# A change to a kernel

A Trainium2 kernel in Tile. Each change is traced through the code before it is run; then its result is given, and at the end why.

## The inputs

From the reference program:

~~~python
D_MODEL = 1024
BATCH = 1
SEQ = 1024
DEPTH = 1
ROPE_THETA = 10000.0
EPS = 1e-6
Q_BLOCK = 128
MLA_HEADS = 4
MLA_Q_RANK = 256
MLA_KV_RANK = 256
MLA_NOPE_DIM = 128
MLA_ROPE_DIM = 64
MLA_V_DIM = 128
DIFF_HEADS = 4
DIFF_QK_DIM = 64
DIFF_V_DIM = 2 * DIFF_QK_DIM
MIX_WIDTH = MLA_HEADS * MLA_V_DIM + DIFF_HEADS * DIFF_V_DIM
IN_SPLITS = (MLA_Q_RANK, MLA_KV_RANK, MLA_ROPE_DIM,
             DIFF_HEADS * 2 * DIFF_QK_DIM, DIFF_HEADS * 2 * DIFF_QK_DIM, DIFF_HEADS * DIFF_V_DIM)
IN_COLS = sum(IN_SPLITS)
N_GROUPS = 4
EXPERTS_PER_GROUP = 8
N_EXPERTS = N_GROUPS * EXPERTS_PER_GROUP
TOP_K = 2
D_EXPERT = 512
MOE_BLOCK = 128
CHUNK = 64
N_MIXERS = 2
CONV_WIDTH = 3
N_HEADS = 16
HEAD_DIM = D_MODEL // N_HEADS
LEFT_CHUNKS = 8
BAND = (LEFT_CHUNKS + 1) * CHUNK
MAX_REL_DIST = 256
N_REL = 2 * MAX_REL_DIST + 1
D_FF = (((8 * D_MODEL + 2) // 3 + 255) // 256) * 256
N_CONV_LAYERS = (DEPTH + N_MIXERS - 1) // N_MIXERS
N_ATTN_LAYERS = DEPTH // N_MIXERS
N_ADA = 6
def setup_inputs(seed=0):
    out = dict(first_inputs(seed))
    for name, value in second_inputs(seed + 1).items():
        if name != "x":
            out[name + "_2"] = value
    return out
def setup_inputs(seed=0):
    import zlib
    import numpy as np
    out = dict(_drawn_inputs(seed))
    spreads = {}
    factors = {'norm1_g': 8.0,
     'q_a_norm_g': 8.0,
     'w_q_up': 2.856,
     'kv_a_norm_g': 8.0,
     'lambda_q1': 8.0,
     'lambda_k1': 2.744,
     'lambda_q2': 200.0,
     'lambda_k2': 2.971,
     'subln_g': 8.0,
     'norm2_g': 4.373,
     'b_router_group': 8.0,
     'b_router_expert': 8.0,
     'norm_gains_2': 3.707}
    for name, (base, spread) in spreads.items():
        noise = np.random.default_rng([zlib.crc32(name.encode()), seed]).standard_normal(out[name].shape)
        drawn = base * np.exp(spread * noise) if base else spread * noise
        out[name] = __import__('jax').numpy.asarray(drawn.astype(out[name].dtype))
    for name, factor in factors.items():
        out[name] = (out[name] * factor).astype(out[name].dtype)
    return out
~~~

## The kernel

This version passes the check below. Parts that the changes do not touch are left out, as marked.

~~~python
import math
from contextlib import ExitStack
import numpy as np
import concourse.bass as bass
import concourse.tile as tile
from concourse import mybir
from concourse.masks import make_identity
from concourse._compat import with_exitstack
F32 = mybir.dt.float32
F32R = mybir.dt.float32r
BF16 = mybir.dt.bfloat16
I32 = mybir.dt.int32
U32 = mybir.dt.uint32
AF = mybir.ActivationFunctionType
OP = mybir.AluOpType
AX = mybir.AxisListType
PSUM = bass.MemoryType.PSUM
P = 128
S = 1024
D = 1024
NT = S // P
KD = D // P
EPS = 1e-6
MH = 4
DH = 4
NE = 32
DE = 512
CAP = 96
FF = 2816
# ... lines 30 to 35 left out
V_QG, V_KVG, V_SUB = 192, 194, 196
NV = 197
@with_exitstack
def block_kernel(ctx: ExitStack, tc: tile.TileContext, a, out, dbg=None, upto=99):
    nc = tc.nc
    pe, act, dve, pool, sp = nc.tensor, nc.scalar, nc.vector, nc.gpsimd, nc.sync
    def spool(name, bufs=1, st=None, **kw):
        return (st or ctx).enter_context(tc.tile_pool(name=name, bufs=bufs, reuse_waits="tile", **kw))
    const = spool("const")
# ... lines 45 to 50 left out
    def p2(name):
        return banks["pool"].tile([P, 1024], F32, name=name, tag="p2", bufs=banks["p2"])
# ... lines 53 to 58 left out
    def f32(t):
        return t.bitcast(F32)
# ... lines 61 to 70 left out
    iot = const.tile([P, P], F32, name="iot")
    fill = const.tile([P, 32], F32, name="fill")
    pool.memset(fill, 0.0)
    pool.iota(iot, pattern=[[1, P]], base=0, channel_multiplier=0, allow_small_or_imprecise_dtypes=True)
# ... lines 75 to 113 left out
        for hf in range(2):
# ... lines 115 to 118 left out
    def colv(name, n=8):
        return const.tile([P, n], F32, name=name)
# ... lines 121 to 141 left out
    def ada_finish(acc, which, h):
# ... lines 143 to 146 left out
        c0 = which * 48 + h * 4
# ... lines 148 to 158 left out
    x1_d = scratch("x1_d", S, D)
    h2_d = scratch("h2_d", S, D)
    ys_d = scratch("ys_d", NE * CAP + 1, D)
# ... lines 162 to 176 left out
        for hf in range(2):
# ... lines 178 to 183 left out
    def wload(src, shape, name="w", tag="wraw"):
        raw = wsp.tile(shape, F32, name=name + "raw", tag=tag)
        sp.dma_start(raw, src)
        return raw
    def wunit(src, shape, name="w", eng=None):
        return wsplit(wload(src, shape, name), name, eng)
    def wsplit(raw, name="w", eng=None):
        shape = list(raw.shape)
        hi = wsp.tile(shape, F32R, name=name + "hi", tag="whi")
        lo = wsp.tile(shape, F32R, name=name + "lo", tag="wlo")
        split(hi, lo, raw, eng)
        return hi, lo
# ... lines 196 to 206 left out
    sp.dma_start(lamv, bass.AP(tensor=a["lams"].tensor, offset=a["lams"].offset, ap=[[0, P], [64, 4], [1, 64]]))
# ... lines 208 to 223 left out
    for n_, k_, ty in (("whi", 3, F32R), ("wlo", 3, F32R)):
# ... lines 225 to 229 left out
        for c0, m in segs:
# ... lines 231 to 250 left out
        return pA.tile([P, S], dt, name=name, tag="hl", bufs=KD + 1)
# ... lines 252 to 278 left out
    def ada_sum(pms, acc, half):
# ... lines 280 to 288 left out
        hs = slice(half * 4, half * 4 + 4)
# ... lines 290 to 308 left out
    def h_feat(k):
        hlo[k] = h_slot("hlo", F32R)
        n_ = 2 if k % 4 == 0 else 1
# ... lines 312 to 358 left out
    def ct_chunk(t, pz, hi, lo):
        junk = pA.tile([P, 256], F32, name="cj", tag="rtmp", bufs=2)
# ... lines 361 to 387 left out
        for hf in range(2):
# ... lines 389 to 394 left out
        for hl in range(2):
# ... lines 396 to 411 left out
        for hl in range(2):
# ... lines 413 to 419 left out
    def kv_up(raw):
        kw = upsplit(raw, V_KVG)
# ... lines 422 to 479 left out
    for i, (kind, c) in enumerate(chunks):
# ... lines 481 to 496 left out
        for t in range(NT):
# ... lines 498 to 509 left out
            else:
                cx = pA.tile([P, 320], F32, name="cx", tag="cx", bufs=2)
                n_ = 320 if kind == "cq" else 256
# ... lines 513 to 521 left out
        for hl, st in enumerate((hi, lo)):
# ... lines 523 to 539 left out
    wsp = spool("wsp", 2, side="right")
    st_r = ctx.enter_context(ExitStack())
    pR = spool("pR", 4, st_r, side="right")
# ... lines 543 to 546 left out
    psum_phase(st2, p2=2, pa=2, pb=2)
    NB = 7
    def opt(name, src, pl=None, tag="op", bufs=NB):
# ... lines 550 to 554 left out
    def load_q(kind, h, qp, q=None):
        if q is None:
# ... lines 557 to 563 left out
    def scores(passes):
        ps = p2("ps")
        for hf in range(2):
            cs = slice(hf * 512, (hf + 1) * 512)
            for i, (l, r) in enumerate(passes):
                pe.matmul(ps[:, cs], lhsT=l, rhs=r[:, cs], start=(i == 0), stop=(i == len(passes) - 1))
        return ps
    def exps(ps, name, l):
        nm = small.tile([P, 1], F32, name="nmx", tag="nmx")
        dve.reduce_max(nm, ps, axis=AX.X, negate=True)
# ... lines 574 to 576 left out
    def pT_tiles():
        return [wsp.tile([P, NT, 256], F32R, name="pt" + tag, tag=tag) for tag in ("whi", "wraw")]
    pt0 = [pT_tiles()]
    class Pair:
# ... lines 581 to 584 left out
        def a(self, j):
            q, kk = self.q, sets[self.kind, self.h][0]
            js = slice(j * P, (j + 1) * P)
# ... lines 588 to 596 left out
            else:
                es, ls_ = [], []
                for m in range(2):
                    ps = scores([(q[:, 2 * m + i, js], kk[m]) for i in range(2)])
                    l = small.tile([P, 1], F32, name="l%d" % m, tag="l%d" % m)
                    es.append(exps(ps, "ed", l))
                    ls_.append(l)
# ... lines 604 to 615 left out
        def b(self, j):
            if j == 0:
                self.ph, self.pl = pt0.pop() if pt0 else pT_tiles()
            e = self.e[j]
            js = slice(j * P, (j + 1) * P)
            for hf in range(2):
# ... lines 622 to 626 left out
                ks = slice(hf * 4, hf * 4 + 4)
                split(self.ph[:, ks, js], self.pl[:, ks, js], ptv)
        def c(self):
            po = pa("po")
            vh, vl = (v.rearrange("p (t d) -> p t d", d=P) for v in sets[self.kind, self.h][1])
            for k in range(NT):
                mm3(po[:, 0:256], vh[:, k, :], vl[:, k, :], self.ph[:, k, :], self.pl[:, k, :], k == 0, k == NT - 1)
# ... lines 634 to 657 left out
            act.copy(rb, po[:, 256:512])
            dst = oT[self.qp][:, self.kind * MH + self.h, :]
            if self.kind == 0:
                dve.tensor_tensor(out=dst, in0=po[:, 0:256], in1=rb, op=OP.mult)
            else:
                dve.scalar_tensor_tensor(out=dst, in0=po[:, 0:256], scalar=g8, in1=rb, op0=OP.mult, op1=OP.mult)
# ... lines 664 to 669 left out
    def proj_load(wv, half, tag="wraw"):
        return [wload(wv[:, :, half * 512 + c * 256: half * 512 + (c + 1) * 256], [P, KD, 256], "wp", tag)
# ... lines 672 to 679 left out
    qq = wsp.tile([P, 2, 4, 256], F32R, name="qq", tag="wlo")
    k0 = opt("k0", dk_d[0], wsp, "wlo", 2)
# ... lines 682 to 689 left out
    oT = [pR.tile([P, MH + DH, 256], F32, name="oT", tag="rraw") for _ in range(4)]
    LAG = 2
    done = None
    for u in range(2 * n + LAG + 1):
# ... lines 694 to 700 left out
        if u == 2 * n - 8:
            g1row = pO.tile([P, D], F32, name="g1row")
            for hf in range(2):
# ... lines 704 to 707 left out
                act.copy(g1row[:, hf * 512:(hf + 1) * 512], pt)
# ... lines 709 to 713 left out
        if done is not None:
# ... lines 715 to 721 left out
    if dbg is not None and upto == 2:
        sp.dma_start(dbg["oT"].rearrange("h p s -> p h s"), oT)
        return
    st2.close()
    st_m = ctx.enter_context(ExitStack())
    PM = 5
    pM = spool("pM", PM, st_m)
    st3 = ctx.enter_context(ExitStack())
    pC = spool("pC", 1, st3)
    psum_phase(st3, pt=2, p2=2, pb=1, pc=1)
    def mod_row(pl, name, col):
        r = pl.tile([P, D], F32, name=name)
        bcast_row(r, col)
        return r
    cnt = const.tile([P, NE], F32, name="cnt")
    pool.memset(cnt, 0.0)
    sp.dma_start(ys_d[NE * CAP:NE * CAP + 1, :].rearrange("o (p f) -> (o p) f", p=NE), cnt[0:NE, :])
    tbl = const.tile([P, 2, NE], F32, name="tbl")
    pool.memset(tbl, 0.0)
    eid = const.tile([P, NT, 2], F32, name="eid")
    rank = const.tile([P, NT, 2], F32, name="rank")
    wgt = const.tile([P, NT, 2], F32, name="wgt")
    def o_split(t):
        oh = pC.tile([P, KD, P], F32R, name="oh", tag="oh", bufs=2)
        ol = pC.tile([P, KD, P], F32R, name="ol", tag="ol", bufs=2)
        split(oh, ol, oT[t // 2][:, :, t % 2 * P:(t % 2 + 1) * P])
        return oh, ol
    os_ = [o_split(0), o_split(1)]
    def wq(name, dt=F32):
        return pC.tile([P, 4, 256], dt, name=name, tag="wq", bufs=5)
    for c in (2, 3):
        wo_raw.append([wq("wqraw"), wq("wqraw")])
# ... lines 754 to 759 left out
    xr_ = {}
    def x_load(t):
        xr_[t] = pC.tile([P, D], F32, name="xr", tag="xr", bufs=3)
        sp.dma_start(xr_[t], a["x"][t * P:(t + 1) * P, :])
# ... lines 764 to 772 left out
    def wo_unit(c):
        if c < 3:
            tags = ("whi", "wraw") if c < 2 else ("wlo", "wlo")
            h8, l8 = (wsp.tile([P, KD, 256], F32R, name="wp", tag=tg) for tg in tags)
        hi, lo = [], []
        for q in range(2):
            ks = slice(q * 4, q * 4 + 4)
# ... lines 780 to 786 left out
        wo_u.append((hi, lo))
    def proj_mm(oh, ol, units, ps, c0=0):
        for c, (hi, lo) in enumerate(units):
            for k in range(KD):
                mm3(ps[:, (c0 + c) * 256:(c0 + c + 1) * 256], oh[:, k, :], ol[:, k, :], hi[k], lo[k],
# ... lines 792 to 796 left out
    def router_setup():
        pl = pc("sr")
        for k in range(KD):
            pe.matmul(pl[:, 0:40], lhsT=modv[:, 24 + k:25 + k].to_broadcast([P, P]), rhs=wr[:, k, :],
                      start=(k == 0), stop=(k == KD - 1))
        dve.tensor_tensor(out=br, in0=pl[:, 0:40], in1=br, op=OP.add)
        for k in range(KD):
            pool.tensor_scalar(wra[:, k, :], wr[:, k, :], ac2[:, k:k + 1], None, op0=OP.mult)
    def router(t, xT, r):
        pl = pc("lgt")
        for k in range(KD):
            pe.matmul(pl[:, 0:40], lhsT=xT[:, k, :], rhs=wra[:, k, :], start=(k == 0), stop=(k == KD - 1))
        sm = lambda n, sh, dt=F32: pC.tile([P] + sh, dt, name=n, tag=n, bufs=2)
        lg = sm("lg", [40])
        dve.scalar_tensor_tensor(out=lg, in0=pl[:, 0:40], scalar=r, in1=br, op0=OP.mult, op1=OP.add)
# ... lines 812 to 816 left out
        dve.tensor_scalar(pen, iot[:, 0:4], gi, -1e30, op0=OP.not_equal, op1=OP.mult)
# ... lines 818 to 824 left out
        dve.tensor_copy(eid[:, t, :], j8[:, 0:2])
        ohe, ohr = sm("ohe", [2, NE]), sm("ohr", [2, P])
        for k in range(2):
            dve.tensor_scalar(ohe[:, k, :], iot[:, 0:NE], eid[:, t, k:k + 1], None, op0=OP.is_equal)
        mb = sm("mb", [NE], BF16)
        dve.tensor_tensor(out=mb, in0=ohe[:, 0, :], in1=ohe[:, 1, :], op=OP.add)
        pr = pb("prk")
        pe.matmul(pr[:, 0:NE], lhsT=ltri, rhs=mb, start=True, stop=True)
        pe.matmul(pr[:, NE:2 * NE], lhsT=onesb, rhs=mb, start=True, stop=True)
        gx, ge, gs = sm("gx", [5]), sm("ge", [5]), sm("gs", [1])
        dve.tensor_tensor(out=gx[:, 4:5], in0=e8[:, 1:2], in1=e8[:, 0:1], op=OP.subtract)
        dve.tensor_scalar(gx[:, 0:4], lg[:, 0:4], m8[:, 0:1], None, op0=OP.subtract)
        act.activation(ge, gx, AF.Exp)
        rk = sm("rk", [NE])
        dve.tensor_tensor(out=rk, in0=pr[:, 0:NE], in1=cnt, op=OP.add)
        jk = sm("jk", [NE])
        for k in range(2):
            dve.scalar_tensor_tensor(out=jk, in0=rk, scalar=1.0, in1=ohe[:, k, :], op0=OP.mult, op1=OP.mult,
                                     accum_out=rank[:, t, k:k + 1])
            dve.tensor_scalar(ohr[:, k, :], iot, rank[:, t, k:k + 1], None, op0=OP.is_equal)
        dve.reduce_sum(gs, ge[:, 0:4], axis=AX.X)
# ... lines 846 to 848 left out
        ev = sm("ev", [2, 2, NE])
        for k in range(2):
            for i, v in enumerate((tokv[:, t:t + 1], wgt[:, t, k:k + 1])):
                dve.tensor_scalar(ev[:, k, i, :], ohe[:, k, :], v, None, op0=OP.mult)
        pt = pb("ptb")
        for k in range(2):
            pe.matmul(pt[:, 0:2 * NE], lhsT=ohr[:, k, :], rhs=ev[:, k].rearrange("p a b -> p (a b)"),
                      start=(k == 0), stop=(k == 1))
        dve.tensor_tensor(out=tbl, in0=tbl, in1=pt[:, 0:2 * NE].rearrange("p (a b) -> p a b", b=NE), op=OP.add)
        dve.tensor_tensor(out=cnt, in0=pr[:, NE:2 * NE], in1=cnt, op=OP.add)
    def x1_tile(t, pm):
        ts = slice(t * P, (t + 1) * P)
        x1 = xr_.pop(t)
        for hf in range(2):
            hs = slice(hf * 512, (hf + 1) * 512)
            dve.tensor_tensor(out=x1[:, hs], in0=pm[:, hs], in1=x1[:, hs], op=OP.add)
        if t + 2 < NT:
            x_load(t + 2)
        (act if t == NT - 1 else sp).dma_start(x1_d[ts, :], x1)
        xT = pC.tile([P, KD, P], F32, name="x1T", tag="x1T", bufs=1)
        for hf in range(2):
# ... lines 870 to 873 left out
            (dve.tensor_copy if hf else act.copy)(xT[:, hf * 4:hf * 4 + 4, :], pt.rearrange("p (k n) -> p k n", n=P))
# ... lines 875 to 881 left out
        (act if t == NT - 1 else sp).dma_start(h2_d[ts, :], h2)
    for c in range(2):
        wo_unit(c)
    pms = [p2("pm0"), p2("pm1")]
# ... lines 886 to 895 left out
    for t in range(2, NT):
        oo = o_split(t)
        pm = p2("pm")
        proj_mm(*oo, wo_u, pm)
        x1_tile(t, pm)
    idxg = const.tile([P, NE], I32, name="idxg")
    dve.tensor_scalar(idxg, tbl[:, 0], 4096.0, None, op0=OP.add)
    cmax = const.tile([P, 1], F32, name="cmax")
    dve.reduce_max(cmax, cnt, axis=AX.X)
    cmaxi = const.tile([P, 1], I32, name="cmaxi")
    wsl = tbl[:, 1]
    idxy = const.tile([P, NT, 2], I32, name="idxy")
    iy, io_ = (const.tile([P, NT, 2], F32, name=n_) for n_ in ("iy", "io"))
    dve.scalar_tensor_tensor(out=iy, in0=eid, scalar=float(CAP), in1=rank, op0=OP.mult, op1=OP.add)
# ... lines 910 to 915 stand in the diff
        for nm, src in (("idxg", idxg), ("idxs", idxs), ("wsl", wsl), ("cnt", cnt), ("modv", modv)):
            sp.dma_start(dbg[nm], src)
        return
    st3.close()
# ... lines 920 to 925 stand in the diff
    u_r = a["w_expert_up"].rearrange("e (k p) f -> e p k f", p=P)
    d_r = a["w_expert_down"].rearrange("e (k p) f -> e p k f", p=P)
    XG = 3
    for n_, k_, ty in (("draw", 3, F32), ("whi", 1, F32R)):
        pD.tile([P, 4, DE], ty, name=n_, tag=n_, bufs=k_)
    xg = [pD.tile([P, D], F32, name=f"xg{i}", bufs=1) for i in range(XG)]
    for t_ in xg:
        pool.memset(t_, 0.0)
    HN = 3
    junkx = pD.tile([P, 1], F32, name="junkx", bufs=1)
    uc = [0]
# ... lines 937 to 943 stand in the diff
        uc[0] += 1
# ... lines 945 to 951 stand in the diff
        hi = (wsp if i % 3 < 2 else pD).tile(shape, F32R, name="mhi", tag="whi", bufs=2 if i % 3 < 2 else 1)
        for h in range(2 if i == NU - 1 else 1):
            m = slice(h * shape[1] // 2, (h + 1) * shape[1] // 2) if i == NU - 1 else slice(0, shape[1])
            act.copy(hi[:, m], raw[:, m])
        lo = wsp.tile(shape, F32R, name="mlo", tag="wlo")
        for h in range(2):
            m = slice(h * shape[1] // 2, (h + 1) * shape[1] // 2)
            eng = pool if i < 2 or i == NU - 1 else dve
            eng.tensor_tensor(out=lo[:, m], in0=raw[:, m], in1=f32(hi[:, m]), op=OP.subtract)
        return hi, lo
    def gather(e):
        pool.indirect_dma_start(out=xg[e % XG][:CAP], out_offset=None, in_=h2f,
                                in_offset=bass.IndirectOffsetOnAxis(ap=idxg[:CAP, e:e + 1], axis=0),
                                bounds_check=S - 1, oob_is_err=False)
    def x_t(e):
        xh = pD.tile([P, KD, CAP], F32R, name="xh", tag="xh")
        xl = pD.tile([P, KD, CAP], F32R, name="xl", tag="xl")
        for hf in range(2):
            pt = pb("xT")
            for j in range(4):
                c = (hf * 4 + j) * P
                pe.transpose(pt[:, j * CAP:(j + 1) * CAP], xg[e % XG][:CAP, c:c + P], ident[:CAP, :CAP])
            ptv = pt[:, 0:4 * CAP].rearrange("p (k n) -> p k n", n=CAP)
            ks = slice(hf * 4, hf * 4 + 4)
            act.copy(xh[:, ks], ptv)
            dve.tensor_tensor(out=xl[:, ks], in0=ptv, in1=f32(xh[:, ks]), op=OP.subtract)
        return xh, xl
    def gate_up(e, xt, qs=(0, 1), ps=None):
        xh, xl = xt
        if ps is None:
            ps = p2("gu")
        for q in qs:
            for i, src in enumerate((g_r, u_r)):
                hi, lo = munit(src[e, :, q * 4:q * 4 + 4, :], [P, 4, DE])
                for k in range(4):
                    kk = q * 4 + k
                    mm3(ps[:CAP, i * 512:(i + 1) * 512], xh[:, kk, :], xl[:, kk, :], hi[:, k, :], lo[:, k, :],
                        kk == 0, kk == 7)
        return ps
    def act_s(e, ps):
        sg = pD.tile([P, DE], F32, name="sg", tag="sg", bufs=1)
        sg = sg[:CAP]
        act.activation(sg, ps[:CAP, 0:512], AF.Silu)
        dve.tensor_tensor(out=sg, in0=sg, in1=ps[:CAP, 512:1024], op=OP.mult)
        return sg
    def act_t(e, sg):
        pt = pb("aT")
        for j in range(4):
            pe.transpose(pt[:, j * CAP:(j + 1) * CAP], sg[:, j * P:(j + 1) * P], ident[:CAP, :CAP])
        ah = pD.tile([P, 4, CAP], F32R, name="ah", tag="ah", bufs=1)
# ... lines 1002 to 1012 stand in the diff
                    hs = slice(hf * 512, (hf + 1) * 512)
                    mm3(py[hf][:CAP], ah[:, kk, :], al[:, kk, :], hi[:, k, hs], lo[:, k, hs], kk == 0, kk == 3)
        y = pD.tile([P, D], F32, name="ysb", tag="ysb", bufs=3)[:CAP]
        for hf in range(2):
# ... lines 1017 to 1023 stand in the diff
    gu = gate_up(0, xts[0])
    xts[1] = x_t(1)
    g2row = pD.tile([P, D], F32, name="g2row", bufs=1)
    for hf in range(2):
        pt = pa("g2r")
        for j in range(4):
            pe.transpose(pt[:, j * P:(j + 1) * P], modv[:, 40 + hf * 4 + j:41 + hf * 4 + j].to_broadcast([P, P]), ident)
        act.copy(g2row[:, hf * 512:(hf + 1) * 512], pt)
    for e in range(NE):
        if XG <= e + 2 < NE:
            gather(e + 2)
        sg = act_s(e, gu)
        if e == 1:
            zr = pD.tile([P, 1], F32, name="zr", bufs=1)
            dve.tensor_scalar(zr[0:1], sg[0:1, 0:1], 3e38, 0.0, op0=OP.is_gt, op1=OP.mult)
            dve.tensor_tensor(out=cmaxi[0:1], in0=cmax[0:1], in1=zr[0:1], op=OP.add)
        if e + 1 < NE:
            gu = gate_up(e + 1, xts[e + 1], (0,))
        at = act_t(e, sg)
        if e + 1 < NE:
            gate_up(e + 1, xts[e + 1], (1,), gu)
        if e + 2 < NE:
            xts[e + 2] = x_t(e + 2)
        down(e, at)
    st4.close()
    st_m.close()
    XB = 24
    def overflow():
        stc = ExitStack()
        cp = spool("cold", 1, stc)
        psum_phase(stc, p2=1, pa=2, pb=2)
        def ct(name, sh, dt=F32):
            return cp.tile([P] + sh, dt, name=name)
        nx, tmp = ct("nx", [NE]), ct("ctmp", [NE])
        dve.tensor_scalar(nx, cnt, float(CAP), None, op0=OP.is_gt)
        for j in range(2, S // CAP + 1):
            dve.tensor_scalar(tmp, cnt, float(CAP * j), None, op0=OP.is_gt)
            dve.tensor_tensor(out=nx, in0=nx, in1=tmp, op=OP.add)
        cum = nx
        for i in range(5):
            sh = 1 << i
            nxt = ct(f"cum{i}", [NE])
            dve.tensor_copy(nxt, cum)
            dve.tensor_tensor(out=nxt[:, sh:], in0=cum[:, sh:], in1=cum[:, :NE - sh], op=OP.add)
            cum = nxt
        first = ct("xfirst", [NE])
        dve.tensor_tensor(out=first, in0=cum, in1=nx, op=OP.subtract)
        ntot = ct("ntot", [1], I32)
        dve.tensor_copy(ntot, cum[:, NE - 1:NE])
        be = ct("be", [XB])
        for x in range(XB):
            dve.tensor_scalar(tmp, cum, float(x), None, op0=OP.is_le)
            dve.reduce_sum(be[:, x:x + 1], tmp, axis=AX.X)
        dve.tensor_scalar(be, be, float(NE - 1), None, op0=OP.min)
        blk, t2 = ct("blk", [NT, 2]), ct("t2", [NT, 2])
        dve.tensor_scalar(blk, rank, float(CAP), None, op0=OP.is_ge)
        for j in range(2, S // CAP + 1):
            dve.tensor_scalar(t2, rank, float(CAP * j), None, op0=OP.is_ge)
            dve.tensor_tensor(out=blk, in0=blk, in1=t2, op=OP.add)
        pos = ct("pos", [NT, 2])
        dve.scalar_tensor_tensor(out=pos, in0=blk, scalar=-float(CAP), in1=rank, op0=OP.mult, op1=OP.add)
        xid = ct("xid", [NT, 2])
        oh = ct("ohx", [NE])
        for t in range(NT):
            for k in range(2):
                dve.tensor_scalar(oh, iot[:, 0:NE], eid[:, t, k:k + 1], None, op0=OP.is_equal)
                dve.tensor_tensor(out=oh, in0=oh, in1=first, op=OP.mult)
                dve.reduce_sum(xid[:, t, k:k + 1], oh, axis=AX.X)
# ... lines 1092 to 1097 left out
        for t in range(NT):
            for k in range(2):
                dve.tensor_scalar(ohp, iot, pos[:, t, k:k + 1], None, op0=OP.is_equal)
                dve.tensor_scalar(vals[:, 1, :], iot[:, 0:XB], xid[:, t, k:k + 1], None, op0=OP.is_equal)
                dve.tensor_scalar(vals[:, 0, :], vals[:, 1, :], tokv[:, t:t + 1], None, op0=OP.mult)
                dve.tensor_scalar(vals[:, 2, :], vals[:, 1, :], wgt[:, t, k:k + 1], None, op0=OP.mult)
                dve.tensor_scalar(vals[:, 1, :], vals[:, 1, :], float(k), None, op0=OP.mult)
                pe.matmul(ptab[:, 0:3 * XB], lhsT=ohp, rhs=vals.rearrange("p a b -> p (a b)"),
                          start=(t == 0 and k == 0), stop=(t == NT - 1 and k == 1))
# ... lines 1107 to 1109 left out
        for hf in range(2):
# ... lines 1111 to 1114 left out
            act.copy(grow[:, hf * 512:(hf + 1) * 512], pt)
        zero = ct("cy", [D])
        dve.memset(zero, 0.0)
        for t in range(2 * NT):
# ... lines 1119 to 1122 left out
        with tc.For_i(0, nreg, 1):
            sel, pick = ct("sel", [XB]), ct("pick", [4])
            junk = ct("sjunk", [XB])
            dve.tensor_scalar(sel, iot[:, 0:XB], ctr, None, op0=OP.is_equal)
            for i, src in enumerate((xtab[:, 0, :], xtab[:, 1, :], xtab[:, 2, :], be)):
                dve.tensor_tensor(out=junk, in0=src, in1=sel, op=OP.mult)
                dve.reduce_sum(pick[:, i:i + 1], junk, axis=AX.X)
            dve.tensor_scalar(ctr, ctr, 1.0, None, op0=OP.add)
            gi, si, ei = ct("xgi", [1], I32), ct("xsi", [1], I32), ct("xei", [1], I32)
# ... lines 1132 to 1136 left out
            ereg = nc.sync.value_load(ei[0:1, 0:1], min_val=0, max_val=NE - 1)
            xc = ct("xc", [D])
            pool.memset(xc, 0.0)
            pool.indirect_dma_start(out=xc, out_offset=None, in_=h2_d,
                                    in_offset=bass.IndirectOffsetOnAxis(ap=gi[:, 0:1], axis=0),
                                    bounds_check=S - 1, oob_is_err=False)
            xT_ = ct("xcT", [KD, P])
            for hf in range(2):
# ... lines 1145 to 1148 left out
                act.copy(xT_[:, hf * 4:hf * 4 + 4, :], pt.rearrange("p (k n) -> p k n", n=P))
            ps = p2("cgu")
            for i, src in enumerate((a["w_expert_gate"], a["w_expert_up"])):
                wv = src[bass.ds(ereg, 1), :, :].rearrange("e (k p) f -> p (e k) f", p=P)
                w_ = ct("cw%d" % i, [KD, DE])
# ... lines 1154 to 1164 left out
            act.copy(aT, pt.rearrange("p (k n) -> p k n", n=P))
            w_ = cp.tile([P, 4, D], F32, name="cw2", tag="cw0")
            sp.dma_start(w_, a["w_expert_down"][bass.ds(ereg, 1), :, :].rearrange("e (k p) f -> p (e k) f", p=P))
            yc = ct("cy", [D])
            for hf in range(2):
                hs = slice(hf * 512, (hf + 1) * 512)
                py = pa("cy")
                for k in range(4):
                    pe.matmul(py, lhsT=aT[:, k, :], rhs=w_[:, k, hs], start=(k == 0), stop=(k == 3))
                dve.scalar_tensor_tensor(out=yc[:, hs], in0=py, scalar=pick[:, 2:3], in1=grow[:, hs],
                                         op0=OP.mult, op1=OP.mult)
            pool.indirect_dma_start(out=yo_d, out_offset=bass.IndirectOffsetOnAxis(ap=si[:, 0:1], axis=0),
                                    in_=yc, in_offset=None, bounds_check=2 * S - 1, oob_is_err=False)
        for t in range(NT):
            if t < len(xr_):
                xo = xr_[t]
            else:
                xo = ct("grow", [D])
                sp.dma_start(xo, x1_d[t * P:(t + 1) * P, :])
            for k in range(2):
                yo = ct(("cy", "xc")[k], [D])
                sp.dma_start(yo, yo_d[k * S + t * P:k * S + (t + 1) * P, :])
                dve.tensor_tensor(out=xo, in0=xo, in1=yo, op=OP.add)
            if t >= len(xr_):
                sp.dma_start(x1_d[t * P:(t + 1) * P, :], xo)
# ... lines 1190 to 1213 stand in the diff
    if dbg is not None and upto == 4:
        sp.dma_start(dbg["ys"], ys_d)
        return
    st_h = ctx.enter_context(ExitStack())
    pH = spool("pH", 1, st_h)
    st_ps = ctx.enter_context(ExitStack())
    psum_phase(st_ps, pt=2, p2=3)
    def mcol(name, sc0, gofs):
# ... lines 1222 to 1227 left out
        dve.tensor_tensor(out=c, in0=modv[:, g0:g0 + 8], in1=vec[:, gofs:gofs + 8], op=OP.mult)
        return c
    bcast_row(fnrow, vec[:, V_FN:V_FN + 8])
    act.activation(small.tile([P, 1], F32, name="sqt"), fnrow[:, 0:1], AF.Sqrt, scale=0.0)
    am_c = mcol("am_c", 56, V_NG)
    bcast_row(amrow, am_c)
    pt = ptb("smT")
    pe.transpose(pt[0:KD, 0:P], modv[:, 48:56], ident)
# ... lines 1236 to 1242 stand in the diff
        sq = pl.tile([P, width], F32, name="sqj", tag="sqj", bufs=1)
        ss = small.tile([P, 1], F32, name="sst", tag="sst")
        act.activation(sq, src, AF.Square, accum_out=ss)
        return ss
# ... lines 1247 to 1291 stand in the diff
        dve.scalar_tensor_tensor(out=v[:, 1:2], in0=ss[:, 1:2], scalar=-0.5 / D, in1=ss[:, 0:1],
                                 op0=OP.mult, op1=OP.add)
        r = small.tile([P, 2], F32, name="cn_r", tag="cnr")
        act.activation(r, v, AF.Sqrt, scale=-2.0)
        dve.reciprocal(r, r)
        for i in (1, 0):
            y, e = r[:, i:i + 1], small.tile([P, 1], F32, name="cn_e", tag="ne1")
            dve.scalar_tensor_tensor(out=e, in0=y, scalar=v[:, i:i + 1], in1=y, op0=OP.mult, op1=OP.mult)
            dve.scalar_tensor_tensor(out=y, in0=e, scalar=1.5, in1=y, op0=OP.add, op1=OP.mult)
        if t == NT - 1:
            dve.tensor_tensor(out=r[:, 0:1], in0=r[:, 0:1], in1=gate[:, 0:1], op=OP.mult)
        if t < 2:
            dg = const.tile([P, P], F32, name="diag", tag="diag", bufs=2)
            dve.tensor_scalar(dg, ident, r[:, 1:2], None, op0=OP.mult)
            for hf in range(2):
                pt = ptb("hT")
                ks = slice(hf * 4, hf * 4 + 4)
                rs = sel8[:, ks].rearrange("c k n -> c (k n)")
                pe.matmul(pt, lhsT=smh, rhs=rs, start=True, stop=False)
                pe.matmul(pt, lhsT=sml, rhs=rs, start=False, stop=False)
                for j in range(4):
                    c = (hf * 4 + j) * P
                    pe.matmul(pt[:, j * P:(j + 1) * P], lhsT=x2[:, c:c + P], rhs=dg, start=False, stop=j == 3)
                split(hh[:, ks, ts], hl[:, ks, ts], pt.rearrange("p (k n) -> p k n", n=P))
        else:
            h_rows(t, xa, r[:, 1:2], amrow, smrow, x2, hh, hl, pool if t<7 else dve)
# ... lines 1318 to 1323 stand in the diff
        return pY.tile([P, *sh], dt, name="s_" + tag, tag=tag)
    cc, adt, uu, sw = slot("cc", 2, S), slot("st", 4, 512), slot("uu", 2, S), slot("sw", 4, 4, P)
    st6 = ctx.enter_context(ExitStack())
    pF = spool("pF", 1, st6)
    def feat_acc(ps, hi, lo, j, n0, n):
        cs, ns = slice(j * P, (j + 1) * P), slice(n0, n0 + n)
        for k in range(KD):
            mm3(ps[:, ns], hi[:, k, cs], lo[:, k, cs], hh[:, k, ns], hl[:, k, ns], k == 0, k == KD - 1)
    def feat_mm(hi, lo, j):
        ps = p2("fm")
        ada_step(3)
        for hf in range(2):
            feat_acc(ps, hi, lo, j, hf * 512, 512)
        return ps
    H = 512
    def wino_b(pl):
        hq = lambda k, c: [x[:, k * 4:k * 4 + 4, c * H:(c + 1) * H] for x in (hh, hl)]
        b = {"11": hq(0, 0), "21": hq(1, 0), "12": hq(0, 1), "22": hq(1, 1), "T4": hq(0, 1)}
        for i in (1, 2, 3):
            b[f"T{i}"] = [pl.tile([P, 4, H], F32R, name=f"t{i}{x}", tag=f"t{i}{x}") for x in "hl"]
        return b
    def wino_tmp(pl):
        return [pl.tile([P, H], F32, name=n_, tag=n_) for n_ in ("p1c", "u2", "u3")]
    def wino_t(b, pl, t4, e3=None):
        def sub(eng, dst, x, y):
            eng.tensor_tensor(out=dst, in0=x, in1=y, op=OP.subtract)
        for q in range(4):
            cs = slice(q * P, (q + 1) * P)
            v = lambda n_: [f32(y[:, :, cs]) for y in b[n_]]
            t1, t2, t3 = (x.rearrange("p (k n) -> p k n", n=P) for x in wino_tmp(pl))
            t4q = t4[:, :, cs]
            def put_t(eng, n_, src):
                act.copy(b[n_][0][:, :, cs], src)
                sub(eng, b[n_][1][:, :, cs], src, f32(b[n_][0][:, :, cs]))
# ... lines 1358 to 1369 left out
    def wino_t4(b, t4):
        for q in range(4):
            cs = slice(q * P, (q + 1) * P)
            split(b["T4"][0][:, :, cs], b["T4"][1][:, :, cs], t4[:, :, cs])
    def w_sums(sw, raw):
# ... lines 1375 to 1377 left out
        pool.tensor_tensor(out=sw[:, 1], in0=a11, in1=a21, op=OP.subtract)
        pool.tensor_tensor(out=sw[:, 2], in0=sw[:, 0], in1=a11, op=OP.subtract)
        pool.tensor_tensor(out=sw[:, 3], in0=a12, in1=sw[:, 2], op=OP.subtract)
    def w_pair(name):
        return [wsp.tile([P, 4, 4, P], F32R, name=name + x, tag="w" + x) for x in ("hi", "lo")]
# ... lines 1383 to 1392 left out
    def wino(units, load, sw, b, pl, handle, last=None):
# ... lines 1394 to 1396 left out
        for i, u in enumerate(units):
# ... lines 1398 to 1403 left out
            dst, fin, end = handle(u)
            p1c, u2, u3 = wino_tmp(pl)
            def prod(w, j, n_):
                ps = pb("wm")
                ada_step(1 + (j == 0))
                for k in range(4):
                    mm3(ps, w[0][:, j, k, :], w[1][:, j, k, :], b[n_][0][:, k, :], b[n_][1][:, k, :], k == 0, k == 3)
# ... lines 1411 to 1413 left out
            act.copy(p1c, prod(w1, 0, "11"))
# ... lines 1415 to 1417 left out
            add(dst(1), ps, u2)
            add(dst(3), ps, u3)
# ... lines 1420 to 1422 left out
            add(dst(0), prod(w2, 0, "21"), p1c)
            fin(0)
            add(dst(2), prod(w2, 1, "T4"), u3)
            fin(2)
            add(dst(1), prod(w2, 2, "22"), dst(1))
# ... lines 1428 to 1431 left out
    def ada_conv():
        wv = a["ada_w_2"].rearrange("(k p) n -> p k n", p=P)
        steps = [(h, k) for h in range(4, 12) for k in range(KD)]
        def load(n_):
            if n_ < len(steps):
                h, k = steps[n_]
                sp.dma_start(adt[:, n_ % 3, :], wv[:, k, h * 512:(h + 1) * 512])
        load(0)
        load(1)
        for n_, (h, k) in enumerate(steps):
            load(n_ + 2)
            raw = adt[:, n_ % 3, :]
# ... lines 1444 to 1455 left out
    cg[0] = const.tile([P, 16], F32, name="cact3", tag="gate2")
# ... lines 1457 to 1464 left out
    pss = {x: p2("fm") for x in ((0, 0), (0, 1), (1, 0))}
    for n0 in range(0, S, 256):
        for (i, j), ps in pss.items():
            feat_acc(ps, *first_u[i], j, n0, 256)
    for j in range(2):
        act.copy(cc[:, j], pss[0, j])
    bw = wino_b(pF)
    t4 = adt
    for j in range(2):
        ps = pss.get((1, j)) or feat_mm(*first_u[1], j)
# ... lines 1475 to 1484 left out
    for j in range(2):
        act.copy(cc[:, j], feat_mm(*nu, j))
# ... lines 1487 to 1489 left out
    def c_handle(u):
        i, jp = u
        blk = lambda x: (lambda n_: x[:, n_ // 2, n_ % 2 * H:n_ % 2 * H + H])
        cb, ub = blk(cc), blk(uu)
        def fin(n_):
            if i == 2:
                (pool if n_ > 1 else dve).tensor_tensor(out=ub(n_), in0=ub(n_), in1=cb(n_), op=OP.mult)
            elif i == 0:
                (pool if n_ > 1 else dve).tensor_tensor(out=cb(n_), in0=ub(n_), in1=cb(n_), op=OP.mult)
# ... lines 1499 to 1526 left out
    for n_, (hf, kp) in enumerate((hf, kp) for hf in range(2) for kp in range(4)):
        ks, ts = slice(kp * 2, kp * 2 + 2), slice(hf * 512, (hf + 1) * 512)
        if kp < 3:
            y_ = yr[:, (3 * hf + kp) % 2]
# ... lines 1531 to 1534 left out
    hh, hl = h2h, h2l
# ... lines 1536 to 1599 left out
    def gu_raw(u):
        g, up = u
        c0 = up * FF + g * 256
# ... lines 1603 to 1624 left out
    def f_handle(u):
# ... lines 1626 to 1635 left out
        dst = ao if up else av
# ... lines 1637 to 1653 left out
    psum_phase(ctx, pb=8)
# ... lines 1655 to 1658 left out
    for n_, k_, w_ in (("s1", 7, 2), ("s2", 7, 2), ("yy", 8, 2), ("pp", 2, 4)):
# ... lines 1660 to 1663 left out
    def p_tile(src, src2=None):
        i = pc_[0] % 6
        pc_[0] += 1
        pl, tag, nb = ((wsp, "whi", 2), (wsp, "wlo", 2), (pK, "pp", 2))[(0, 1, 0, 1, 2, 2)[i]]
# ... lines 1668 to 1819 left out
~~~

## The check

Each version is built for the chip and then run in the instruction-level simulator with its race detector on. The run must end, and the outputs must be finite and agree with the reference within bounds. A version can fail by a data race, a semaphore race, a deadlock, NaN or inf, wrong values, a read of memory that it has not written, or a refusal by the build. The simulator fills memory that was never written with NaN and refuses most reads of bytes that still belong to an earlier tile. Tile gives a tile its slot at its first write; tiles of one tag take their slots in the order in which the code first writes them, while other ready work may be reordered; a deadlock over slots is found when the kernel is built.

## Change 1, to the kernel above

~~~diff
--- before.py
+++ after.py
@@ -910,6 +910,10 @@
     dve.tensor_scalar(io_, rank, float(CAP), 1e6, op0=OP.is_ge, op1=OP.mult)
     dve.tensor_tensor(out=iy, in0=iy, in1=io_, op=OP.add)
     dve.tensor_scalar(idxy, iy, float(NE * CAP), None, op0=OP.min)
+    idxf = const.tile([P, 2, 2], I32, name="idxf")
+    dve.tensor_scalar(io_[:, 0:2], eid[:, 0:2], float(NE - 1), 1e6, op0=OP.is_equal, op1=OP.mult)
+    dve.tensor_tensor(out=iy[:, 0:2], in0=iy[:, 0:2], in1=io_[:, 0:2], op=OP.add)
+    dve.tensor_scalar(idxf, iy[:, 0:2], float(NE * CAP), None, op0=OP.min)
     if dbg is not None and upto == 3:
         sp.dma_start(dbg["x1"], x1_d)
         sp.dma_start(dbg["h2"], h2_d)
@@ -920,6 +924,8 @@
     st_o.close()
     st4 = ctx.enter_context(ExitStack())
     pD = spool("pD", 2, st4)
+    st_x = ctx.enter_context(ExitStack())
+    pX = spool("pX", 1, st_x, side="right")
     psum_phase(st4, p2=2, pa=2, pb=2)
     h2f = h2_d
     g_r = a["w_expert_gate"].rearrange("e (k p) f -> e p k f", p=P)
@@ -937,7 +943,8 @@
     rawp = [(pM, "mraw", PM)] * PM + [(pR, "rraw", 4)] * 4 + [(wsp, "wraw", 2)] * 2
     rawp += [(pD, "draw", HN)] * HN
     NU = 6 * NE
-    rawe = [(pM, "mraw", PM)] * PM + [(wsp, "wraw", 2)] * 2 + [(pR, "rraw", 4)] * 4 + [(pD, "draw", HN)] * HN
+    rawq = [rawp[p_ % len(rawp)] for p_ in range(NU + 9)
+            if not (1 <= p_ // len(rawp) <= 9 and p_ % len(rawp) == p_ // len(rawp))]
     raws = []
     def munit(src, shape):
         i = uc[0]
@@ -945,7 +952,7 @@
         if i == 2:
             for r_ in raws[:2]:
                 dve.tensor_tensor(out=junkx, in0=r_[:, 0, 0:1], in1=xg[0][:, 0:1], op=OP.add)
-        pl, tag, nb = (rawp if i < len(rawp) else rawe)[i % len(rawp)]
+        pl, tag, nb = rawq[i]
         raw = pl.tile(shape, F32, name="mraw", tag=tag, bufs=nb)
         raws.append(raw)
         sp.dma_start(raw, src)
@@ -1002,11 +1009,39 @@
         al = pD.tile([P, 4, CAP], F32R, name="al", tag="al", bufs=1)
         split(ah.rearrange("p k n -> p (k n)"), al.rearrange("p k n -> p (k n)"), pt[:, 0:4 * CAP])
         return ah, al
+    xr_ = []
+    def x1_load(t):
+        x_ = pR.tile([P, 2, D], F32, name="x1r", tag="rraw")
+        sp.dma_start(x_, x1_d[t * P:(t + 2) * P, :].rearrange("(t p) d -> p t d", p=P))
+        xr_.extend([x_[:, 0, :], x_[:, 1, :]])
+    def ygather(t, k, idx=None):
+        pool.indirect_dma_start(out=xr_[t], out_offset=None, in_=ys_d, bounds_check=NE * CAP,
+                                in_offset=bass.IndirectOffsetOnAxis(ap=(idx or idxy)[:, t, k:k + 1], axis=0),
+                                compute_op=OP.add, oob_is_err=True)
+    def last_rows():
+        tk = pX.tile([P, 2], F32, name="tk")
+        oh = pX.tile([P, 2, P], F32R, name="ohl")
+        for t in range(2):
+            dve.tensor_scalar(tk[:, t:t + 1], tbl[:, 0, NE - 1:NE], 4096.0 - t * P, None, op0=OP.add)
+            dve.tensor_scalar(oh[:, t], iot, tk[:, t:t + 1], None, op0=OP.is_equal)
+        return oh
     def down(e, at):
         ah, al = at
         py = [pa("y0"), pa("y1")]
         for q in range(2):
+            if e == NE - 1 and q:
+                x1_load(0)
+                for t in range(2):
+                    ygather(t, 0, idxf)
             hi, lo = munit(d_r[e, :, q * 2:q * 2 + 2, :], [P, 2, D])
+            if e == NE - 1 and q:
+                for t in range(2):
+                    ygather(t, 1, idxf)
+                first_r.append(cload(1, 0))
+                for t in range(2, NT, 2):
+                    x1_load(t)
+                first_r.append(cload(2, 0))
+                oh_.append(last_rows())
             for hf in range(2):
                 for k in range(2):
                     kk = q * 2 + k
@@ -1017,7 +1052,17 @@
             hs = slice(hf * 512, (hf + 1) * 512)
             dve.scalar_tensor_tensor(out=y[:, hs], in0=py[hf][:CAP], scalar=wsl[:CAP, e:e + 1], in1=g2row[:CAP, hs],
                                      op0=OP.mult, op1=OP.mult)
+            if e == NE - 1:
+                yh, yl = (yhl[i][:CAP, hs] for i in range(2))
+                act.copy(yh, y[:, hs])
+                dve.tensor_tensor(out=yl, in0=y[:, hs], in1=f32(yh), op=OP.subtract)
         (sp if e >= NE - 2 else pool).dma_start(ys_d[e * CAP:(e + 1) * CAP, :], y)
+    wc = a["conv_w_in_2"].rearrange("(k p) n -> p k n", p=P)
+    def cload(i, jp):
+        c0 = i * D + jp * 256
+        return wload(wc[:, :, c0:c0 + 256], [P, KD, 256], "cw")
+    first_r, oh_ = [], []
+    yhl = [pX.tile([P, D], F32R, name="y" + n_) for n_ in ("h", "l")]
     for e in range(XG):
         gather(e)
     xts = {0: x_t(0)}
@@ -1190,24 +1235,12 @@
         stc.close()
     st5 = ctx.enter_context(ExitStack())
     pE = spool("pE", 1, st5, side="right")
-    wc = a["conv_w_in_2"].rearrange("(k p) n -> p k n", p=P)
     fnrow, amrow = (pE.tile([P, D], F32, name=n_) for n_ in ("fnrow", "amrow"))
     sqj = pE.tile([P, D], F32, name="sqj")
     sel8 = pE.tile([KD, KD, P], F32R, name="sel8")
     dve.tensor_copy(sel8, ident[0:KD, 0:KD, None].to_broadcast([KD, KD, P]))
-    def cload(i, jp):
-        c0 = i * D + jp * 256
-        return wload(wc[:, :, c0:c0 + 256], [P, KD, 256], "cw")
     def cunit(i, jp):
         return wsplit(cload(i, jp), "cw")
-    first_r = [cload(1, 0)]
-    xr_ = []
-    def x1_load(t):
-        x_ = pR.tile([P, 2, D], F32, name="x1r", tag="rraw")
-        sp.dma_start(x_, x1_d[t * P:(t + 2) * P, :].rearrange("(t p) d -> p t d", p=P))
-        xr_.extend([x_[:, 0, :], x_[:, 1, :]])
-    for t in (0, 2):
-        x1_load(t)
     creg = nc.values_load(cmaxi[0:1, 0:1], min_val=0, max_val=S)
     with tc.If(creg > CAP):
         overflow()
@@ -1236,7 +1269,7 @@
     smrow = mod_row(pE, "smrow", modv[:, 48:56])
     smh, sml = (pE.tile([KD, P], F32R, name=n_) for n_ in ("smh", "sml"))
     split(smh, sml, pt[0:KD, 0:P])
-    first_u = [wsplit(first_r[0], "cw")]
+    first_u = [wsplit(r_, "cw") for r_ in first_r]
     def hsplit():
         return (pH.tile([P, KD, S], F32R, name="hh", tag="hhi"), pH.tile([P, KD, S], F32R, name="hl", tag="hlo"))
     def sumsq(pl, src, width):
@@ -1247,45 +1280,28 @@
     gate = const.tile([P, 16], F32, name="gate2", tag="gate2")
     pool.memset(gate, 1.0)
     hh, hl = hsplit()
-    junk = const.tile([P, 1], F32, name="junk")
-    xb_ = {}
-    def ygather(t, k):
-        kw = dict(compute_op=OP.add, oob_is_err=True)
-        dst = xr_[t]
-        if k and t < 2:
-            dst = xb_[t] = pE.tile([P, D], F32, name="xb", tag="xb", bufs=4)
-            kw = dict(oob_is_err=False)
-        pool.indirect_dma_start(out=dst, out_offset=None, in_=ys_d, bounds_check=NE * CAP,
-                                in_offset=bass.IndirectOffsetOnAxis(ap=idxy[:, t, k:k + 1], axis=0), **kw)
-    GO = [[(t, 0), (t, 1)] for t in range(NT)]
+    for t in range(2):
+        pl = p2("yl")
+        for hf in range(2):
+            hs = slice(hf * 512, (hf + 1) * 512)
+            for i, y_ in enumerate(yhl):
+                pe.matmul(pl[:, hs], lhsT=oh_[0][:CAP, t], rhs=y_[:CAP, hs], start=i == 0, stop=i == 1)
+        dve.tensor_tensor(out=xr_[t], in0=pl, in1=xr_[t], op=OP.add)
+    for t in range(2, NT, 2):
+        for k in range(2):
+            for t_ in (t, t + 1):
+                ygather(t_, k)
     for t in range(NT):
         ts = slice(t * P, (t + 1) * P)
         xa = pE.tile([P, D], F32, name="xa", tag="xa", bufs=4)
-        if t not in xb_:
-            xb_[t] = pE.tile([P, D], F32, name="xb", tag="xb", bufs=4)
+        xb = pE.tile([P, D], F32, name="xb", tag="xb", bufs=2)
         x2 = xr_[t]
-        for q in GO[t]:
-            ygather(*q)
-        xb = xb_[t]
-        late = {0: NU - 2, 2: NU - 1}
-        if t in late:
-            dve.tensor_tensor(out=junk, in0=raws[late[t]][:, 0, 0:1], in1=(x2 if t >= 2 else xb)[:, 0:1], op=OP.add)
-            x1_load(4 + 2 * (late[t] == NU - 1))
-        if t == 1:
-            dve.tensor_tensor(out=junk, in0=raws[NU - 4][:, 0, 0:1], in1=x2[:, 0:1], op=OP.add)
-            first_r.append(cload(2, 0))
-            first_u.append(wsplit(first_r[1], "cw"))
-        if t == 6:
-            for r_ in first_r:
-                dve.tensor_tensor(out=junk, in0=r_[:, 0, 0:1], in1=x2[:, 0:1], op=OP.add)
-        if t < 2:
-            dve.tensor_tensor(out=x2, in0=x2, in1=xb, op=OP.add)
         ss = small.tile([P, 2], F32, name="ssc", tag="ssc")
         act.activation(sqj, x2, AF.Square, accum_out=ss[:, 0:1])
         dve.tensor_tensor(out=xa, in0=x2, in1=fnrow, op=OP.mult)
         act.activation(sqj, xa, AF.Square, accum_out=ss[:, 1:2])
         if t < 2:
-            (pool if t else dve).tensor_tensor(out=x2, in0=xa, in1=amrow, op=OP.mult)
+            dve.tensor_tensor(out=x2, in0=xa, in1=amrow, op=OP.mult)
         v = small.tile([P, 2], F32, name="vc", tag="vc")
         dve.tensor_scalar(v[:, 0:1], ss[:, 0:1], -0.5 / D, -0.5 * EPS, op0=OP.mult, op1=OP.add)
         dve.tensor_scalar(ss[:, 0:1], v[:, 0:1], EPS, None, op0=OP.mult)
@@ -1318,6 +1334,7 @@
         act.activation(xb, xa, AF.Copy, scale=r[:, 0:1])
         sp.dma_start(x3_d[ts, :], xb)
     st5.close()
+    st_x.close()
     st_r.close()
     pY = spool("pY", 1, side="right")
     def slot(tag, *sh, dt=F32):
~~~

### Trace

1. The diff, hunk by hunk.
   - `idxf` [P,2,2] in `const`; `io_[:, 0:2]` and `iy[:, 0:2]` rewritten.
   - New right-side pool `pX`, opened after `pD`.
   - `rawe` gives way to `rawq`, which permutes the slots of tags mraw, rraw, wraw and draw.
   - `x1_load`, `ygather` and `last_rows` are defined before `down`. At `e == 31`, `q == 1` they load x1 into rraw, gather with `idxf` and load `cw` into wraw.
   - `down` for expert 31 also writes `yh`/`yl` in `pX`.
   - `cload` and `xr_` move earlier; `first_u` now splits both units.
   - The norm loop loses its junk reads and `xb_`. A one-hot matmul into `p2("yl")` adds expert 31, and `xb` goes from 4 to 2 buffers.
   - `st_x.close()` follows `st5.close()`.

2. Does `idxf` hide exactly expert 31? `io_` becomes 1e6 where eid is 31, is added to `iy`, and `min` caps at 32*96 = 3072. That is the zero row, written by `sp.dma_start(ys_d[NE * CAP:...` from `cnt`. `idxy` was computed before `iy` is rewritten, and in-order tile dependencies keep it so. Overflow ranks were already above 1e6. Closed.

3. Is `rawq` long enough? `rawp` has 5+4+2+3 = 14 entries. There are 192+9 = 201 positions, and rows 1 to 9 each lose one, which leaves 192. Unit 0 is position 0 (mraw). Unit 100 lies past the nine skips, at position 109, column 11 (draw). Unit 191 is position 200, column 4 (mraw). Row 13 covers units 173 to 186, so rraw is last used by units 178-181 and wraw by 182-183.

4. Can the early loads block? The tail is units 184-187 for `gate_up(31)`, 188-189 for `down(30)` and 190-191 for `down(31)`. `x1_load(0)` comes before unit 191 and needs unit 178's slot, consumed in `gate_up(30)`. The later three x1 loads take the slots of units 179-181, and the two `cload`s those of 182-183. No consumer of those units comes after the loads, so there is no slot cycle.

5. Can the Pool queue cycle? The k=0 gathers wait for every `ys_d` write up to expert 30. Written behind them for Pool is unit 191's `lo` subtraction, since `eng = pool if ... i == NU - 1`. The write of expert 30 goes out on sp and needs no unit later than 189, so no path leads back to unit 191. Closed.

6. Are the accumulating gathers ordered? The Trainium skill's DMA page says that an accumulate reads its destination and writes it later, and that the earlier DMA's semaphore must be waited for. `x1_load`, the k=0 gather and the k=1 gather all name `xr_[t]` as output, so Tile sees write-after-write and supplies the waits. The later write `ys_d[e * CAP:...]` follows the gathers as a write after a read. `(idx or idxy)` relies on a tile being truthy, as does `pss.get((1, j)) or feat_mm(...)`.

7. Is the one-hot right? `idxg` is `tbl[:, 0] + 4096`, so `tbl` holds token minus 4096. For t=0 the addend is 4096, for t=1 it is 3968. An unfilled slot gives 4096 or 3968, neither in `iot`. For a token in the tile, `oh[r, t, n]` is 1 at its row, and the matmul of [96,128] against [96,512] puts y[r] on partition n. Each `hf` fills one 2 KiB bank with its own start and stop. `yh` and `yl` are written on rows 0 to 95, and only those are read. `y` already carries `wsl` and `g2row`. The values are right.

8. What goes with the removed blocks? The junk reads of `raws` held slots until chosen points; no value depended on them. `overflow()` now finds eight entries in `xr_`, so it adds into resident tiles before the remaining gathers. Addition commutes, and the tiles are loaded. Any use of `junk` in left-out lines is not visible.

9. Are the pools nested properly? On the right stand wsp, pR, pX, then pE. They close as st5, st_x, st_r. Closed.

10. Does `pX` fit during the expert loop? Bytes per partition:
    - wsp: wraw, whi and wlo, two each of 8192: 49152.
    - pR: 4 x 8192 = 32768. pM: 5 x 8192 = 40960.
    - pD: draw 24576, whi 8192, xg 12288, xh 2 x 3072 = 6144, xl 6144, sg 2048, ah and al 3072, ysb 12288, g2row 4096. Together 78848, besides `junkx` and `zr`.

    The sum is 201728. `pX` adds `yh` and `yl` at 4096 each, `ohl` 1024 and `tk` 8: 9224. The total is 210952.

11. What remains? The Trainium skill's SBUF page gives 224 KiB active less 16 KiB of descriptor scratch, about 208 KiB, that is 212992. That leaves 2040 bytes for `const` and `small`. Printed `const` tiles: iot 512, fill 128, cnt 128, tbl 256, eid/rank/wgt 192, idxg 128, iy/io/idxy 192, idxf 16, cmax and cmaxi 8, making 1560. The two `diag` buffers add 1024 and `gate2` 64: 2648, already past 2040. Still uncounted are `ident` (512 at [P,P] fp32), `vec` (197 columns, up to 788), `modv` and `small`. Their declarations are left out, but all four are used on both sides of this phase.

12. Does that disagree with the passing code? Without `pX` the same sum is 201728 plus some 5 KiB, about 207000, which fits below 212992 with roughly 6 KiB spare. A growth of 9224 exceeds that spare. The later cut of `xb` from four to two frees 8192 in `pE`, which is opened only after `pD` closes, so it gives nothing back here.

13. Weighing. Slots, queue order, accumulate order, masking and the one-hot all close. The space sum in the expert loop goes over by a few KiB, on every schedule and before any run. The doubt is the exact usable size, which the skill states as approximate. The forecast is a build refusal for lack of SBUF space. If it fits, the riskiest access is the early accumulate into `xr_[t]`, closed by the shared destination.

Verdict before the run: the build refuses it (chance of passing: 39 in 100).

### Result

The version was refused by the build.

~~~text
ValueError: Not enough space for pool "pX" with 9.03125 kb per partition, max_allocated=0 in MemoryType.SB. There was 2.1875 kb per partition left
  Pool allocated at kernel.py:43
  line 1834, in kernel: block_kernel(tc, aps, out)
~~~

## Trying a fix

Steps 10 to 13 found this. The message gives 9.03125 KB for "pX" (8192 + 1024 + `tk` padded to 32 bytes) and 2.1875 KB left. A repair moves `yhl`'s 8192 bytes into the `whi` slots, which outlive `pD`; the second `cw` split must then follow `yhl`'s matmuls.

~~~diff
--- before.py
+++ after.py
@@ -1049,4 +1049,7 @@
                     mm3(py[hf][:CAP], ah[:, kk, :], al[:, kk, :], hi[:, k, hs], lo[:, k, hs], kk == 0, kk == 3)
         y = pD.tile([P, D], F32, name="ysb", tag="ysb", bufs=3)[:CAP]
+        if e == NE - 1:
+            yt = wsp.tile([P, 2, D], F32R, name="yhl", tag="whi")
+            yhl.extend([yt[:, 0, :], yt[:, 1, :]])
         for hf in range(2):
             hs = slice(hf * 512, (hf + 1) * 512)
@@ -1062,6 +1065,5 @@
         c0 = i * D + jp * 256
         return wload(wc[:, :, c0:c0 + 256], [P, KD, 256], "cw")
-    first_r, oh_ = [], []
-    yhl = [pX.tile([P, D], F32R, name="y" + n_) for n_ in ("h", "l")]
+    first_r, oh_, yhl = [], [], []
     for e in range(XG):
         gather(e)
@@ -1270,5 +1272,5 @@
     smh, sml = (pE.tile([KD, P], F32R, name=n_) for n_ in ("smh", "sml"))
     split(smh, sml, pt[0:KD, 0:P])
-    first_u = [wsplit(r_, "cw") for r_ in first_r]
+    first_u = [wsplit(first_r[0], "cw")]
     def hsplit():
         return (pH.tile([P, KD, S], F32R, name="hh", tag="hhi"), pH.tile([P, KD, S], F32R, name="hl", tag="hlo"))
@@ -1288,4 +1290,5 @@
                 pe.matmul(pl[:, hs], lhsT=oh_[0][:CAP, t], rhs=y_[:CAP, hs], start=i == 0, stop=i == 1)
         dve.tensor_tensor(out=xr_[t], in0=pl, in1=xr_[t], op=OP.add)
+    first_u.append(wsplit(first_r[1], "cw"))
     for t in range(2, NT, 2):
         for k in range(2):
~~~

`pX` falls to 1056 bytes, below the 2240 left. `yhl` takes the `whi` slot of unit 189, the first `cw` split that of unit 190, and the second waits only for matmuls written before it. In the norm phase `pX` costs less than the 8192 bytes that `xb` gave back. What may still show is a fault in the early gathers or in left-out lines that the refusal hid. Chance of passing: 76 in 100.

The patched version passed the check.

The run confirms that the patched version builds and passes; it was not run on a chip. The patch cures the fault: `yhl` reuses `whi` storage. It gives up overlap of the second `cw` split with `yhl`'s life. "waits only for matmuls" is false: the split also needs the `cload(2, 0)` data and the end of the `f32(yh)` read. By size, a `wlo` slot is another place. No run tested the later split alone.

## Why change 1 failed

The rule comes from the message: all pools open at once must fit the partition, and a saving in a pool that opens only after `st4.close()` does not count. Before the change no `pX` stood beside `pD` in the expert loop, so the pools open there fitted.

On a chip. The build refuses this version, so no program exists and nothing reaches a chip.

The trace in hindsight. Steps 10 to 12 decided it: the space sum over the pools open together, with the `pE` saving excluded.

Step 3 is false: "Unit 100 lies past the nine skips, at position 109, column 11 (draw)". It lies past seven skips, at position 107, column 9, a `wraw` slot.

Step 10 is false in "9224": the pool takes 9248 bytes, because `tk` is rounded to 32, so its total of 210952 becomes 210976.

Step 11 leaves out the same rounding: its "2040 bytes" becomes 2016. With `idxf`, `cmax` and `cmaxi` rounded to 32 bytes each, its 1560 becomes 1632 and its 2648 becomes 2720, which is still past what is left.

Step 12 is false in "roughly 6 KiB spare": 2240 bytes were left, and its "growth of 9224" is 9248. Its base of "some 5 KiB" for `const` and `small` was a guess over left-out declarations.

The first result settles whether the pool fits; it gives the space left, not the usable size. Gather order and masking were not run in the refused version. The patched version ran with both as the change wrote them, and passed.

To carry over. When a change opens a new SBUF pool beside a nearly full phase, add up every pool open at that moment with rounded tile sizes, and do not credit savings in a pool that opens only later.
